# A change to a kernel

A Trainium2 kernel in raw Bass. Each change is traced through the code before it is run; then its result is given, and at the end why.

## The inputs

From the reference program:

~~~python
D_MODEL = 1024
BATCH = 1
SEQ = 512
DEPTH = 2
GRID_W = 64
CTX_LEN = 256
NORM_EPS = 1e-6
HEAD_DIM = D_MODEL // 16
GLA_HEADS = 4
GLA_DV = HEAD_DIM
GLA_DK = HEAD_DIM // 2
GLA_GATE_RANK = 16
GLA_TAU = 16.0
GLA_CHUNK = 64
NAT_HEADS = 4
NAT_DH = HEAD_DIM
NAT_WIN_R = 8
NAT_WIN_C = 16
DIFF_HEADS = 4
DIFF_DH = HEAD_DIM
Q_BLOCK = 128
ROPE_BASE = 10000.0
PEER_HEADS = 8
PEER_NKEYS = 128
PEER_EXPERTS = PEER_NKEYS * PEER_NKEYS
PEER_QDIM = 128
PEER_HALF = PEER_QDIM // 2
PEER_TOPK = 16
PEER_TOKEN_BLOCK = 128
GLA_WIDTH = GLA_HEADS * GLA_DV
NAT_WIDTH = NAT_HEADS * NAT_DH
DIFF_WIDTH = DIFF_HEADS * 2 * DIFF_DH
MIX_WIDTH = GLA_WIDTH + NAT_WIDTH + DIFF_WIDTH
PROJ_SIZES = (GLA_HEADS * GLA_DK, GLA_HEADS * GLA_DK, GLA_WIDTH, GLA_WIDTH, GLA_GATE_RANK, GLA_GATE_RANK,
              NAT_WIDTH, NAT_WIDTH, NAT_WIDTH, DIFF_WIDTH, DIFF_WIDTH, DIFF_WIDTH)
PROJ_WIDTH = sum(PROJ_SIZES)
kernel_name = "hybrid_gla_natten_diffattn_peer_dit"
def setup_inputs(seed: int = 0) -> dict:
    key = jax.random.key(seed)
    ks = jax.random.split(key, 21)
    D = D_MODEL
    def nrm(k, shape, s):
        return jax.random.normal(k, shape, jnp.float32) * s
    return {
        "x": nrm(ks[0], (BATCH, SEQ, D), 1.0),
        "c": nrm(ks[1], (BATCH, D), 1.0),
        "ctx": nrm(ks[2], (BATCH, CTX_LEN, D), 1.0),
        "c_ctx": nrm(ks[3], (D,), 1.0),
        "ada_w": nrm(ks[4], (DEPTH, D, 6 * D), 0.5 * D ** -0.5),
        "ada_b": nrm(ks[5], (DEPTH, 6 * D), 0.01),
        "norm1_g": 1.0 + nrm(ks[6], (DEPTH, D), 0.02),
        "norm2_g": 1.0 + nrm(ks[7], (DEPTH, D), 0.02),
        "w_in": nrm(ks[8], (DEPTH, D, PROJ_WIDTH), D ** -0.5),
        "gla_gate_up": nrm(ks[9], (DEPTH, 2, GLA_GATE_RANK, GLA_HEADS * GLA_DK), GLA_GATE_RANK ** -0.5),
        "gla_gate_b": 1.0 + nrm(ks[10], (DEPTH, 2, GLA_HEADS * GLA_DK), 0.1),
        "gla_norm_g": 1.0 + nrm(ks[11], (DEPTH, GLA_WIDTH), 0.02),
        "nat_rpb": nrm(ks[12], (DEPTH, NAT_HEADS, 2 * NAT_WIN_R - 1, 2 * NAT_WIN_C - 1), 0.1),
        "diff_lambda": nrm(ks[13], (DEPTH, 4, DIFF_DH), 0.1),
        "diff_norm_g": 1.0 + nrm(ks[14], (DEPTH, DIFF_WIDTH), 0.02),
        "w_out": nrm(ks[15], (DEPTH, MIX_WIDTH, D), MIX_WIDTH ** -0.5),
        "peer_wq": nrm(ks[16], (DEPTH, D, PEER_HEADS * PEER_QDIM), D ** -0.5),
        "peer_subkeys": nrm(ks[17], (DEPTH, 2, PEER_NKEYS, PEER_HALF), PEER_HALF ** -0.5),
        "peer_u": nrm(ks[18], (DEPTH, PEER_EXPERTS, D), D ** -0.5),
        "peer_v": nrm(ks[19], (DEPTH, PEER_EXPERTS, D), PEER_HEADS ** -0.5),
        "final_g": 1.0 + nrm(ks[20], (D,), 0.02),
    }
def setup_inputs(seed=0):
    import zlib
    import numpy as np
    out = dict(_drawn_inputs(seed))
    spreads = {}
    factors = {'ada_b': 3.184,
     'norm1_g': 5.821,
     'norm2_g': 15.387,
     'gla_gate_b': 5.074,
     'gla_norm_g': 8.0,
     'nat_rpb': 8.0,
     'diff_lambda': 5.866,
     'diff_norm_g': 37.867,
     'final_g': 8.747}
    for name, (base, spread) in spreads.items():
        noise = np.random.default_rng([zlib.crc32(name.encode()), seed]).standard_normal(out[name].shape)
        drawn = base * np.exp(spread * noise) if base else spread * noise
        out[name] = jnp.asarray(drawn.astype(out[name].dtype))
    for name, factor in factors.items():
        out[name] = (out[name] * factor).astype(out[name].dtype)
    return out
~~~

## The kernel

This version passes the check below. Parts that the changes do not touch are left out, as marked.

~~~python
from contextlib import ExitStack
from math import exp as _exp
import numpy as np
import concourse.bass as bass
from concourse import mybir
ALU = mybir.AluOpType
ACT = mybir.ActivationFunctionType
F32 = mybir.dt.float32
U8 = mybir.dt.uint8
U32 = mybir.dt.uint32
AX_X = mybir.AxisListType.X
P = 128
D = 1024
KD = D // P
# ... lines 15 to 25 left out
HEADS = 4
# ... lines 27 to 29 left out
NLEV = len(LEVELS) + 1
TAU = 16.0
PH, TOPK, NKEYS = 8, 16, 128
SLOTS = PH * TOPK
EXPERTS = NKEYS * NKEYS
RING = 8
NEG = -3.0e38
# ... lines 37 to 42 left out
    for a, pos in enumerate((t // GRID_W, t % GRID_W)):
# ... lines 44 to 50 left out
        same = j // (2 * s) == i // (2 * s)
# ... lines 52 to 58 left out
    iota = np.broadcast_to(np.arange(16, dtype=np.float32), (P, 16))
# ... lines 60 to 63 left out
class Stage:
    def __init__(self, nc, name):
        self.nc, self.name, self.sems, self.gathers, self.stack = nc, name, [], [], ExitStack()
    def sem(self, name):
        s = self.stack.enter_context(self.nc.semaphore(f"{self.name}_{name}"))
        self.sems.append(s)
        return s
    def sb(self, name, shape, dt=F32):
        return self.stack.enter_context(self.nc.sbuf_tensor(f"{self.name}_{name}", shape, dt))
    def ps(self, name, shape):
        return self.stack.enter_context(self.nc.psum_tensor(f"{self.name}_{name}", shape, F32))
    def __enter__(self):
        return self
    def __exit__(self, *e):
        if e[0] is None:
            with self.nc.Block() as block:
                @block.sync
                def _(sp):
                    for s in self.sems:
                        sp.sem_clear(s)
                if self.gathers:
                    @block.gpsimd
                    def _(pool):
                        pool.dma_reset()
# ... lines 88 to 100 stand in the diff
    return bass.AP(ap.tensor, ap.offset, [[0, n]] + [list(x) for x in ap.ap][-1:])
class Model:
    pass
def setup(nc, m):
    NC, RINGW = 12, 4
    with Stage(nc, "setup") as st:
        w = st.sb("ada", [P, RINGW, KD, 512])
        cond = st.sb("cond", [2 * KD, P])
        silu_rows = st.sb("silurows", [2 * KD, P])
        rows = st.sb("rows", [2, NC * 512])
        pad = st.sb("pad", [DEPTH * HEADS * 15, P])
        acc = st.ps("acc", [P, 4, 512])
        tr = st.ps("tr", [P, 512])
        consts, conds, biases, rpb = st.sem("consts"), st.sem("conds"), st.sem("biases"), st.sem("rpb")
        ada = [st.sem(f"ada{i}") for i in range(RINGW)]
        silu_ready, used, added = st.sem("silu"), st.sem("used"), st.sem("added")
# ... lines 117 to 173 left out
def norm_modulate(nc, m, l, gain, which, t0, HT, st, block, ht, rows_of, H=None, after=None, squares=True):
# ... lines 175 to 178 left out
    tr = st.ps("htr", [P, 2, 2, 512])
    rows, ssq, mean, root, inv = (st.sem(x) for x in ("mod_rows", "ssq", "mean", "root", "inv"))
    coef, hs, hb, trs, shifts = (st.sem(x) for x in ("coef", "hscaled", "h", "htr", "shifts"))
    ev0, ev1 = ht
    tiles = list(range(t0, NT))
# ... lines 184 to 259 left out
        acc = st.ps("acc", [P, BANKS, 512])
# ... lines 261 to 314 left out
        def sb(name, shape, dt=F32):
            return ctx.enter_context(nc.sbuf_tensor(name, shape, dt))
        m.X = sb("X", [P, NT, D])
        m.silu = sb("silu", [P, 2, KD])
# ... lines 319 to 321 left out
        m.ident = m.small[:, 0:P]
        m.block = m.small[:, P:P + 256]
        m.window = m.small[:, P + 256:P + 256 + GRID_W]
        m.iota = m.small[:, P + 256 + GRID_W:SMALL]
        m.ug = [ctx.enter_context(nc.semaphore(f"u_rows{i}")) for i in range(RING)]
        m.vg = [ctx.enter_context(nc.semaphore(f"v_rows{i}")) for i in range(RING)]
# ... lines 328 to 354 left out
def bcast(ap, at, n):
    dims = [list(x) for x in ap.ap]
    return bass.AP(ap.tensor, ap.offset, dims[:at] + [[0, n]] + dims[at:])
def stretch(ap, n):
    dims = [list(x) for x in ap.ap]
    assert dims[-1][1] == 1
    return bass.AP(ap.tensor, ap.offset, dims[:-1] + [[0, n]])
# ... lines 362 to 364 left out
    orders = [[0, 1, 2, 3, 4, 5], [1, 0, 5, 4, 3, 2]]
    with ExitStack() as ctx:
        def sb(name, shape):
            return ctx.enter_context(nc.sbuf_tensor(f"gla{l}_{name}", shape, F32))
        QT, KT = sb("QT", [P, TOK]), sb("KT", [P, TOK])
        B = sb("B", [P, 2, NT, P + 1])
        QW = sb("QW", [P, 2, TOK])
        S = sb("S", [P, 2, NT, 256])
        gla_gates(nc, m, l, PR, QT, KT, B, QW, S, orders)
        gla_scores(nc, m, l, t0, PR, Y, QT, KT, B, QW, S, orders)
def gla_gates(nc, m, l, PR, QT, KT, B, QW, S, orders):
    with Stage(nc, f"gates{l}") as st:
# ... lines 377 to 381 left out
        U = st.sb("U", [P, 2, 256])
        tr = st.ps("tr", [P, 2, 512])
        Z = st.ps("Z", [P, 2, 1024])
        acc = st.ps("acc", [P, 2, 512])
        small, btr, bready, trs, qk, evq, evk, evg, zs = (st.sem(x) for x in (
            "small", "btr", "bready", "trs", "qk", "evq", "evk", "evg", "zs"))
        lns, expd, expw, gs, minz, kw, ktr, kn, us, upd, chain, aux, args = (st.sem(x) for x in (
            "lns", "expd", "expw", "gs", "minz", "kw", "ktr", "kn", "us", "upd", "chain", "aux", "args"))
        zbs = st.sem("zbs")
        steps = [(d, n) for n in range(NT - 1) for d in range(2)]
        with nc.Block() as block:
# ... lines 393 to 433 left out
            def _(act):
# ... lines 435 to 451 left out
                    nc.scalar.activation(e3, first, ACT.Exp, scale=1.0 / TAU).then_inc(expw, 1)
                    nc.scalar.activation(g3, second, ACT.Exp, scale=1.0 / TAU).then_inc(expw, 1)
                    nc.scalar.activation(tot[:, d], B[:, d, :, P], ACT.Exp, scale=1.0 / TAU).then_inc(expd, 1)
                for i, (d, n) in enumerate(steps):
                    act.wait_ge(ktr, i + 1)
# ... lines 457 to 463 stand in the diff
                dve.wait_ge(btr, 1)
                nc.vector.tensor_copy(bcol[:], acc[:, 0, 0:2]).then_inc(bready, 1)
                for t in range(NT):
                    dve.wait_ge(trs, t + 1)
                    nc.vector.tensor_scalar(QT[:, t * P:(t + 1) * P], tr[:, t % 2, 0:P], 32 ** -0.5, None, ALU.mult).then_inc(evq, 1)
                    nc.vector.tensor_copy(GT[:, :, t * P:(t + 1) * P], tr[0:16, t % 2, 2 * P:4 * P].rearrange(
                        "p (d n) -> p d n", d=2)).then_inc(evg, 1)
                dve.wait_ge(bready, 1)
                for d in range(2):
                    dve.wait_ge(zs, d + 1)
                    nc.vector.tensor_scalar(g[:, d], Z[:, d, 0:TOK], bcol[:, d:d + 1], None, ALU.add).then_inc(zbs, 1)
                for d in range(2):
# ... lines 476 to 478 left out
                    for t in range(NT):
                        ins = nc.vector.tensor_tensor_scan(B[:, d, t, 1:P + 1], ones[:], g[:, d, t * P:(t + 1) * P], 0.0,
# ... lines 481 to 500 left out
def gla_scores(nc, m, l, t0, PR, Y, QT, KT, B, QW, S, orders):
    tiles = [(d, t) for d in range(2) for t in range(t0, NT)]
    n_dir = NT - t0
    BANKS = 6
    POOL_HEADS = 2
    with Stage(nc, f"glascore{l}") as st:
        levels = st.sb("levels", [P, NLEV, P])
        masks = st.sb("masks", [P, 2, NLEV, P], U8)
        K = st.sb("K", [P, 3, NLEV - 1, P])
        Q = st.sb("Q", [P, 2, NLEV, HEADS, P])
        A = st.sb("A", [P, 2, HEADS, P])
        sc = st.ps("sc", [P, BANKS, 512])
        O = st.ps("O", [P, 2, 512])
# ... lines 514 to 656 left out
def attention(nc, m, l, PR, Y, kind):
    diff = kind == "diff"
    maps = 2 if diff else 1
    last = l == DEPTH - 1
    CQ = 4 if diff else 2
# ... lines 662 to 670 left out
    with Stage(nc, f"{kind}{l}") as st:
        QT, KT = st.sb("QT", [P, CQ, 2, TOK]), st.sb("KT", [P, CQ, TOK])
        E = st.sb("E", [P, 2, maps, TOK])
        AT = st.sb("AT", [P, 2, TOK])
        stat = st.sb("stat", [P, 3, 16])
        S = st.ps("S", [P, 2, 1024])
        tr = st.ps("tr", [P, 2, 512])
        O = st.ps("O", [P, 2, 512])
        names = ("prep", "evq", "evk", "scores", "negs", "exps", "sums", "chain", "probs", "trs", "eva", "evb", "outs",
                 "oev")
        prep, evq, evk, scores, negs, exps, sums, chain, probs, trs, eva, evb, outs, oev = (st.sem(x) for x in names)
# ... lines 682 to 688 left out
        else:
# ... lines 690 to 697 left out
            g_gains, g_silus, g_chain, g_mean, g_root = (st.sem(x) for x in ("ggains", "gsilus", "gchain", "gmean", "groot"))
            rotary, biases, biased, pchain = st.sem("rotary"), st.sem("biases"), st.sem("biased"), st.sem("pchain")
        with nc.Block() as block:
            @block.sync
            def _(sp):
# ... lines 703 to 709 left out
                for half in range(2):
                    for h in range(HEADS):
                        src = bass.AP(row.tensor, (l * HEADS + h) * 15 * GRID_W * P + GRID_W - 1, [[P - 1, GRID_W], [GRID_W * P, 15], [1, GRID_W]])
                        sp.dma_start(bias[GRID_W * half:GRID_W * half + GRID_W, h, half:half + 15], src).then_inc(biases, 16)
            @block.gpsimd
# ... lines 715 to 721 stand in the diff
                    nc.gpsimd.tensor_tensor(b[:, h], b[:, h], bcast(m.window, 1, 14), ALU.add).then_inc(biased, 1)
                pool.wait_ge(rotary, 16)
                for t in range(CT, NT):
                    cos = bcast(rope[:, t - CT, 0:64], 1, 8)
                    sin = rope[:, t - CT, 64:128].rearrange("p (a h f) -> p a h f", a=2, h=2)
                    for c0 in (DQ, DK):
# ... lines 728 to 730 left out
                        for half in range(2):
                            src = x.rearrange("p (g a h f) -> p g a h f", g=8, a=2, h=2)[:, :, :, 1 - half]
                            dst = r2[:].rearrange("p (g a h f) -> p g a h f", g=8, a=2, h=2)[:, :, :, half]
                            ins = nc.gpsimd.tensor_tensor(dst, src, bcast(sin[:, :, half], 1, 8), ALU.mult)
# ... lines 735 to 737 left out
            def _(pe):
                for t in range(NT):
# ... lines 740 to 742 left out
                    for c in range(CQ):
                        mm = nc.tensor.transpose(S[:, t % 2, 512 + c * P:512 + (c + 1) * P], PR[:, t, k0 + c * P:k0 + (c + 1) * P], m.ident)
                    for c in range(CQ if t >= tq else 0):
                        mm = nc.tensor.transpose(S[:, t % 2, c * P:(c + 1) * P], PR[:, t, q0 + c * P:q0 + (c + 1) * P], m.ident)
# ... lines 747 to 789 left out
            def _(act):
# ... lines 791 to 831 left out
                for u in range(N):
# ... lines 833 to 838 left out
                    nc.scalar.activation(AT[:, u % 2, 0:n], tr[:, 0, 0:n], ACT.Copy).then_inc(eva, 1)
                    if diff and u >= 2:
                        final(u - 2)
                    if not diff and u == SILU_AT:
                        nc.scalar.activation(g_silu[:, tq:NT], PR[:, tq:NT, GR:GR + 256], ACT.Silu).then_inc(g_silus, 1)
                    if not diff and u == ROOT_AT:
                        act.wait_ge(g_mean, 1)
                        nc.scalar.activation(g_stat[:, 2, 0:n_out * HEADS], g_stat[:, 1, 0:n_out * HEADS], ACT.Sqrt).then_inc(g_root, 1)
                if diff:
                    final(N - 2)
# ... lines 849 to 855 stand in the diff
                    dve.wait_ge(prep, t + 1)
                    nc.vector.tensor_copy(KT[:, :, t * P:(t + 1) * P], S[:, t % 2, 512:512 + CQ * P].rearrange(
                        "p (c n) -> p c n", n=P)).then_inc(evk, 1)
                if diff:
                    dve.wait_ge(loads, 16)
                    nc.vector.tensor_tensor_reduce(out=sq[:, 0:64], in0=lam[:, 0], in1=lam[:, 1], scale=1.0, scalar=0.0,
                                                   op0=ALU.mult, op1=ALU.add, accum_out=lamv[:, 0:1])
                    nc.vector.tensor_tensor_reduce(out=sq[:, 64:128], in0=lam[:, 2], in1=lam[:, 3], scale=1.0, scalar=0.0,
                                                   op0=ALU.mult, op1=ALU.add, accum_out=lamv[:, 1:2]).then_inc(lams, 1)
# ... lines 865 to 884 left out
                def combine(u):
# ... lines 886 to 889 left out
                    if diff:
# ... lines 891 to 893 left out
                        nc.vector.scalar_tensor_tensor(out=E[:, s, 0, 0:nk], in0=E[:, s, 1, 0:nk], scalar=stat[:, r, 10:11],
                                                       in1=E[:, s, 0, 0:nk], op0=ALU.mult, op1=ALU.add).then_inc(probs, 1)
                    elif wide[u]:
                        link(nc.vector.tensor_tensor(stat[:, r, 6:7], stat[:, r, 4:5], stat[:, r, 5:6], ALU.add))
                        link(nc.vector.reciprocal(stat[:, r, 8:9], stat[:, r, 6:7]))
                    else:
                        link(nc.vector.reciprocal(stat[:, r, 8:9], stat[:, r, 4:5]))
                def final(u):
                    t, h = units[u]
# ... lines 903 to 909 stand in the diff
                        done(nc.vector.tensor_tensor(g_sq[:, tq:NT], o, o, ALU.mult))
                    elif step == 1:
                        done(nc.vector.tensor_reduce(g_stat[:, 0, 0:n], g_sq[:, tq:NT].rearrange("p t (h v) -> p (t h) v", v=64),
                                                     AX_X, ALU.add))
                    elif step == 2:
                        nc.vector.tensor_scalar(g_stat[:, 1, 0:n], g_stat[:, 0, 0:n], 1.0 / 64, EPS, ALU.mult, ALU.add).then_inc(g_mean, 1)
# ... lines 916 to 949 left out
def out_project(nc, m, l, t0, Y):
    tiles = list(range(t0, NT))
    n = len(tiles) * HEADS
    rstat = m.rstat
    with Stage(nc, f"out{l}") as st:
        w = st.sb("w", [P, KD, D])
        gate = st.sb("gate", [P, 2, D])
        YT = st.sb("YT", [P, KD, TOK])
        part = st.sb("part", [P, 2, 512])
        tr = st.ps("tr", [P, 2, 2, 512])
        acc = st.ps("acc", [P, 4, 512])
        gain, junk = st.sb("gain", [P, 512]), st.sb("junk", [P, D])
        squared = st.sem("squared")
        gains, means, roots, chain, normed = (st.sem(x) for x in ("gains", "means", "roots", "chain", "normed"))
        ws, gates, trs, ev0, ev1, prods, scaled, added = (st.sem(x) for x in (
            "w", "gates", "trs", "ev0", "ev1", "prods", "scaled", "added"))
        with nc.Block() as block:
# ... lines 967 to 973 left out
            def _(pe):
                for i, t in enumerate(tiles):
# ... lines 976 to 978 left out
                    for k in range(KD):
                        if k == KD // 2:
                            pe.wait_ge(normed, i + 1)
                        mm = nc.tensor.transpose(tr[:, i % 2, k // 4, (k % 4) * P:(k % 4 + 1) * P],
# ... lines 983 to 985 left out
                for i, t in enumerate(tiles):
                    pe.wait_ge(ev0, i + 1)
                    pe.wait_ge(ev1, i + 1)
                    for half in range(2):
# ... lines 990 to 992 left out
                        for k in range(KD):
                            mm = nc.tensor.matmul(acc[:, j % 4], YT[:, k, t * P:(t + 1) * P], w[:, k, half * 512:(half + 1) * 512],
# ... lines 995 to 997 left out
            def _(act):
                act.wait_ge(means, 1)
                nc.scalar.activation(rstat[:, 2, 0:n], rstat[:, 1, 0:n], ACT.Sqrt).then_inc(roots, 1)
                for i, t in enumerate(tiles):
                    act.wait_ge(trs, i + 1)
                    nc.scalar.activation(YT[:, 0:4, t * P:(t + 1) * P], tr[:, i % 2, 0].rearrange("p (k n) -> p k n", n=P),
                                         ACT.Copy).then_inc(ev0, 1)
                for i, t in enumerate(tiles):
                    act.wait_ge(added, 2 * i + 2)
                    if i:
                        act.wait_ge(squared, i)
# ... lines 1009 to 1015 stand in the diff
                dve.wait_ge(roots, 1)
                link(nc.vector.reciprocal(rstat[:, 3, 0:n], rstat[:, 2, 0:n]))
                def evacuate(i):
                    t = tiles[i]
                    dve.wait_ge(trs, i + 1)
                    nc.vector.tensor_copy(YT[:, 4:8, t * P:(t + 1) * P],
                                          tr[:, i % 2, 1].rearrange("p (k n) -> p k n", n=P)).then_inc(ev1, 1)
                for i, t in enumerate(tiles):
                    for h in range(HEADS):
                        o = Y[:, t, 512 + h * 128:640 + h * 128]
                        ins = nc.vector.scalar_tensor_tensor(out=o, in0=o, scalar=rstat[:, 3, i * HEADS + h:i * HEADS + h + 1],
# ... lines 1027 to 1048 left out
def finish(nc, m, out):
    with Stage(nc, "finish") as st:
        g, junk, stat, y = st.sb("g", [P, D]), st.sb("junk", [P, D]), st.sb("stat", [P, 4, LT]), st.sb("y", [P, LT, D])
        rows, ssq, mean, root, inv, ys, stored = (st.sem(x) for x in ("rows", "ssq", "mean", "root", "inv", "y", "stored"))
        with nc.Block() as block:
# ... lines 1054 to 1069 left out
            def _(dve):
# ... lines 1071 to 1076 left out
                for t in range(LT):
                    nc.vector.scalar_tensor_tensor(out=y[:, t], in0=m.X[:, CT + t], scalar=stat[:, 3, t:t + 1], in1=g[:],
                                                   op0=ALU.mult, op1=ALU.mult).then_inc(ys, 1)
def peer(nc, m, l, t0):
    with ExitStack() as ctx:
        def sb(name, shape, dt=F32):
            return ctx.enter_context(nc.sbuf_tensor(f"peer{l}_{name}", shape, dt))
        H = sb("H", [P, NT, D])
        QT = sb("QT", [P, PH, TOK])
        sub = sb("sub", [P, NKEYS])
        s = Model()
        s.QT, s.sub, s.H = QT, sub, H
        s.val, s.idx = sb("val", [P, 2, PH, TOPK]), sb("idx", [P, 2, PH, TOPK], U32)
# ... lines 1090 to 1096 stand in the diff
        with nc.sbuf_tensor(f"H2T{l}", [P, KD, TOK], F32) as HT:
            peer_queries(nc, m, l, t0, HT, s)
        s.turned = sb("turned", [P, 2, P], U32)
        s.dots, s.gelu, s.w = sb("dots", [P, 2, SLOTS]), sb("gelu", [P, SLOTS]), sb("w", [P, SLOTS])
        s.U, s.V = sb("U", [P, RING, D]), sb("V", [P, RING, D])
        s.spread = sb("spread", [P, P * 32])
        s.G, s.part_out = sb("G", [P, 2, D]), sb("partout", [P, D])
        if l + 1 < DEPTH:
            s.ada, s.rows = sb("ada", [P, KD, 256]), sb("adarows", [2, 512])
        peer_tiles(nc, m, l, t0, s)
def peer_queries(nc, m, l, t0, HT, s):
    spans = [(t0 * P, t0 * P + 256), (t0 * P + 256, TOK)]
    work = [(h, a, b) for a, b in spans for h in range(PH)]
    SEARCH_AT = [3, 7, 10, 12] if t0 == 0 else [3, 7, 11, 15]
    SOFT_AFTER = 13 if t0 == 0 else 15
    with Stage(nc, f"query{l}") as st:
        w = st.sb("w", [P, KD, D])
        rows = st.sb("rows", [NKEYS, 2, 64])
        scratch = st.sb("scratch", [P, 6, D])
        acc = st.ps("acc", [P, 2, 512])
        ps = st.ps("keys", [P, 2, 512])
        sems = search_sems(st)
        ws = [st.sem("w0"), st.sem("w1")]
        ht = st.sem("ht0"), st.sem("ht1")
        keys, trs, turned, prods = (st.sem(x) for x in ("keys", "trs", "turned", "prods"))
        with nc.Block() as block:
# ... lines 1123 to 1130 left out
            def _(pe):
                pe.wait_ge(keys, 16)
                nc.tensor.transpose(ps[:, 0, 0:NKEYS], rows[:].rearrange("n s d -> n (s d)"), m.ident).then_inc(trs, 1)
                for i, (h, a, b) in enumerate(work):
# ... lines 1135 to 1143 left out
                    if i >= 2:
                        pe.wait_ge(sems.queries, i - 1)
                    for k in range(KD):
                        mm = nc.tensor.matmul(acc[:, i % 2, 0:b - a], w[:, k, h * P:(h + 1) * P], HT[:, k, a:b],
                                              start=k == 0, stop=k == KD - 1)
                    mm.then_inc(prods, 1)
            @block.scalar
            def _(act):
                for i, (h, a, b) in enumerate(work):
                    act.wait_ge(prods, i + 1)
                    nc.scalar.activation(s.QT[:, h, a:b], acc[:, i % 2, 0:b - a], ACT.Copy).then_inc(sems.queries, 1)
                    if i == SOFT_AFTER:
# ... lines 1156 to 1167 stand in the diff
    for n in range(2 * step, 2 * step + 2):
# ... lines 1169 to 1235 stand in the diff
    T = len(tiles)
    GROUPS, GROUP = 32, 4
    RGROUPS = RING // GROUP
    u_rows, v_rows = (m.a[n].rearrange("l e d -> (l e) d") for n in ("peer_u", "peer_v"))
    more = l + 1 < DEPTH
# ... lines 1241 to 1248 stand in the diff
        ps = st.ps("keys", [P, 2, 512])
        tr = st.ps("tr", [P, 512])
        mod = st.ps("mod", [P, 512])
        sems = search_sems(st)
        ug, vg = m.ug, m.vg
        st.gathers = ug + vg
        dots, gelus, weights, sums, scaled, zeroed, gates = (st.sem(x) for x in (
            "dots", "gelus", "weights", "vsums", "scaled", "zeroed", "gates"))
        etr, wtr, turned, spread = (st.sem(x) for x in ("etr", "wtr", "turned", "spread"))
# ... lines 1258 to 1289 stand in the diff
                    sp.dma_start(s.G[:, stream], row_bcast(mod_row(m, l, stream, 5))).then_inc(gates, 16)
                if more:
                    w, b = m.ada_w[l + 1].rearrange("(k p) n -> p k n", p=P), m.ada_b[l + 1:l + 2]
                    for i in range(CHUNKS):
                        if i:
                            sp.wait_ge(modded, i)
                        sp.dma_start(s.ada[:], w[:, :, i * CW:(i + 1) * CW]).then_inc(adas, 16)
                        if i % 2 == 0:
                            if i:
                                sp.wait_ge(stored, 16 * (i // 2))
                            for row in range(2):
                                sp.dma_start(s.rows[row:row + 1], b[:, i * CW:(i + 2) * CW]).then_inc(rows_in, 16)
# ... lines 1302 to 1307 left out
            def _(act):
                act.wait_ge(zeroed, 1)
                for j in range(T + 1):
                    if j:
                        act.wait_ge(dots, SLOTS * j)
                        if j > 1:
                            act.wait_ge(weights, j - 1)
                        nc.scalar.activation(s.gelu[:], s.dots[:, (j - 1) % 2], ACT.Gelu_apprx_tanh).then_inc(gelus, 1)
                        act.wait_ge(wtr, j)
                        act.wait_ge(sums, GROUPS * (j - 1))
                        for g in range(GROUP):
                            place = bass.AP(s.spread[:].tensor, g * 32 * 32, [[P * 32, P], [33, 32]])
                            ins = nc.scalar.activation(place, tr[:, P + 32 * g:P + 32 * g + 32], ACT.Copy)
                        ins.then_inc(spread, 1)
                    if j + 1 < T:
# ... lines 1323 to 1368 stand in the diff
                        dve.wait_ge(gates, 16 * len(streams))
# ... lines 1370 to 1383 stand in the diff
                        nc.vector.tensor_tensor_reduce(out=s.U[:, n % RING], in0=s.U[:, n % RING], in1=s.H[:, tiles[j]],
                                                       scale=1.0, scalar=0.0, op0=ALU.mult, op1=ALU.add,
# ... lines 1386 to 1408 stand in the diff
    from concourse import mybir as _mybir
    from concourse.bass_utils import run_bass_kernel_spmd as _run
    nc = _bacc.Bacc("TRN2", target_bir_lowering=False, num_devices=1)
    arrays, args = {}, {}
    for name, a in list(inputs.items()) + list(shape_constants().items()):
        a = _np.ascontiguousarray(a)
        arrays[f"in_{name}_dram"] = a
        args[name] = nc.dram_tensor(f"in_{name}_dram", a.shape, _mybir.dt.from_np(a.dtype), kind="ExternalInput").ap()
# ... lines 1417 to 1420 left out
~~~

## The check

Each version is built for the chip and then run in the instruction-level simulator with its race detector on. The run must end, and the outputs must be finite and agree with the reference within bounds. A version can fail by a data race, a semaphore race, a deadlock, NaN or inf, wrong values, a read of memory that it has not written, or a refusal by the build. The simulator fills memory that was never written with NaN and refuses most reads of bytes that still belong to an earlier tile.

## Change 1, to the kernel above

~~~diff
--- before.py
+++ after.py
@@ -88,13 +88,17 @@
                         for s in self.gathers:
                             pool.sem_clear(s)
         self.stack.close()
-def linker(eng, sem):
-    count = [0]
-    def link(ins):
-        count[0] += 1
-        ins.then_inc(sem, 1)
-        eng.wait_ge(sem, count[0])
-    return link
+class Chain:
+    def __init__(self, eng, sem):
+        self.eng, self.sem, self.count = eng, sem, 0
+    def mark(self, ins):
+        self.count += 1
+        ins.then_inc(self.sem, 1)
+        return self.count
+    def hold(self, at):
+        self.eng.wait_ge(self.sem, at)
+    def __call__(self, ins):
+        self.hold(self.mark(ins))
 def load(eng, dst, src, sem):
     eng.dma_start(dst, src).then_inc(sem, 16)
 def row_bcast(ap, n=P):
@@ -457,7 +461,7 @@
                     nc.scalar.activation(KN[:, d, orders[d][n]], tr[:, i % 2, 0:P], ACT.Copy).then_inc(kn, 1)
             @block.vector
             def _(dve):
-                link = linker(dve, chain)
+                link = Chain(dve, chain)
                 nc.vector.memset(ones[:], 1.0)
                 nc.vector.memset(B[:, :, :, 0:1], 0.0)
                 link(nc.vector.memset(S[:, :, 0], 0.0))
@@ -715,7 +719,7 @@
             def _(pool):
                 if diff:
                     return
-                link = linker(pool, pchain)
+                link = Chain(pool, pchain)
                 pool.wait_ge(biases, 128)
                 b = bias[:, :, 1:15]
                 for h in range(HEADS):
@@ -849,7 +853,7 @@
                     final(N - 1)
             @block.vector
             def _(dve):
-                link = linker(dve, chain)
+                link = Chain(dve, chain)
                 nc.vector.memset(QT[64:128, :, 0], 0.0).then_inc(zeroed, 1)
                 nc.vector.memset(QT[0:64, :, 1], 0.0).then_inc(zeroed, 1)
                 for t in range(NT):
@@ -903,7 +907,7 @@
                     dve.wait_ge(outs, u + 1)
                     nc.vector.tensor_scalar(Y[:, t, y0 + h * dv:y0 + (h + 1) * dv], O[:, u % 2, 0:dv], stat[:, u % 3, 8:9],
                                             None, ALU.mult).then_inc(oev, 1)
-                done = None if diff else linker(dve, g_chain)
+                done = None if diff else Chain(dve, g_chain)
                 def gla_output(step):
                     o, n = Y[:, tq:NT, 0:256], n_out * HEADS
                     if step == 0:
@@ -1009,7 +1013,7 @@
                     nc.scalar.activation(junk[:], m.X[:, t], ACT.Square, accum_out=m.ssq[:, t:t + 1]).then_inc(squared, 1)
             @block.vector
             def _(dve):
-                link = linker(dve, chain)
+                link = Chain(dve, chain)
                 nc.vector.tensor_scalar(rstat[:, 1, 0:n], rstat[:, 0, 0:n], 1.0 / 128, EPS, ALU.mult, ALU.add).then_inc(means, 1)
                 dve.wait_ge(gains, 16)
                 link(nc.vector.tensor_scalar(gain[:], gain[:], 1.0 - lam_init(l), None, ALU.mult))
@@ -1090,7 +1094,7 @@
         s.top, s.pos = sb("top", [P, PH, TOPK]), sb("pos", [P, PH, TOPK], U32)
         s.rest, s.cand = sb("rest", [P, 2, NKEYS]), sb("cand", [P, 256])
         s.idxf, s.part, s.partf = sb("idxf", [P, 2, PH, TOPK]), sb("part", [P, 2, SLOTS], U32), sb("partf", [P, 2, SLOTS])
-        s.hot, s.sel = sb("hot", [P, SLOTS, TOPK]), sb("sel", [P, 3, SLOTS])
+        s.hot, s.sel = sb("hot", [P, SLOTS // 2, TOPK]), sb("sel", [P, 3, SLOTS])
         s.soft, s.sums = sb("soft", [P, SLOTS]), sb("sums", [P, 2, PH])
         s.chosen, s.expert, s.gate = sb("chosen", [P, 2, SLOTS]), sb("expert", [P, 2, SLOTS], U32), sb("gate", [P, 2, SLOTS])
         s.iota = m.iota
@@ -1156,12 +1160,14 @@
                         softmax_exp(nc, act, s, sems, 0)
             @block.vector
             def _(dve):
-                link = linker(dve, sems.chain)
+                link = Chain(dve, sems.chain)
                 dve.wait_ge(trs, 1)
                 nc.vector.tensor_copy(s.sub[:], ps[:, 0, 0:NKEYS]).then_inc(turned, 1)
-                for h in range(PH):
-                    search(nc, dve, link, s, sems, ps, h)
-                select(nc, dve, link, s, sems, l, 0, 0)
+                for _ in retrieve(nc, dve, link, s, sems, ps, l, 0, 0):
+                    pass
+def key_place(ps, n, half):
+    at = (n % 2 * 2 + half) * NKEYS
+    return ps[:, n // 2 % 2, at:at + NKEYS]
 def key_scores(nc, pe, s, sems, ps, step, queries):
     if step:
         pe.wait_ge(sems.searched, 2 * step)
@@ -1169,67 +1175,107 @@
         h = n % PH
         for half in range(2):
             rows = slice(64 * half, 64 * half + 64)
-            mm = nc.tensor.matmul(ps[:, half, n % 2 * NKEYS:(n % 2 + 1) * NKEYS], queries[rows, h],
+            mm = nc.tensor.matmul(key_place(ps, n, half), queries[rows, h],
                                   s.sub[rows], start=True, stop=True)
     mm.then_inc(sems.keyed, 1)
 def search(nc, dve, link, s, sems, ps, n):
     h = n % PH
     dve.wait_ge(sems.keyed, n // 2 + 1)
-    cols = slice(n % 2 * NKEYS, (n % 2 + 1) * NKEYS)
     val, idx = s.val[:, :, h], s.idx[:, :, h]
+    score = [key_place(ps, n, half) for half in range(2)]
     for half in range(2):
-        ins = nc.vector.max(val[:, half, 0:8], ps[:, half, cols])
-    link(ins)
+        ins = nc.vector.max(val[:, half, 0:8], score[half])
+    at = link.mark(ins)
+    yield
+    link.hold(at)
     for half in range(2):
-        nc.vector.max_index(idx[:, half, 0:8], val[:, half, 0:8], ps[:, half, cols])
-        ins = nc.vector.match_replace(s.rest[:, half], val[:, half, 0:8], ps[:, half, cols], NEG)
+        nc.vector.max_index(idx[:, half, 0:8], val[:, half, 0:8], score[half])
+        ins = nc.vector.match_replace(s.rest[:, half], val[:, half, 0:8], score[half], NEG)
     ins.then_inc(sems.searched, 1)
+    yield
     dve.wait_ge(sems.searched, n + 1)
     for half in range(2):
         ins = nc.vector.max(val[:, half, 8:16], s.rest[:, half])
-    link(ins)
+    at = link.mark(ins)
+    yield
+    link.hold(at)
     for half in range(2):
         nc.vector.max_index(idx[:, half, 8:16], val[:, half, 8:16], s.rest[:, half])
     cand = s.cand[:].rearrange("p (i j) -> p i j", j=TOPK)
-    link(nc.vector.tensor_tensor(cand, stretch(val[:, 0].rearrange("p (i o) -> p i o", o=1), TOPK), bcast(val[:, 1], 1, TOPK), ALU.add))
+    at = link.mark(nc.vector.tensor_tensor(cand, stretch(val[:, 0].rearrange("p (i o) -> p i o", o=1), TOPK),
+                                           bcast(val[:, 1], 1, TOPK), ALU.add))
+    yield
+    link.hold(at)
     top, pos, rest = s.top[:, h], s.pos[:, h], s.rest[:].rearrange("p a b -> p (a b)")
-    link(nc.vector.max(top[:, 0:8], s.cand[:]))
+    at = link.mark(nc.vector.max(top[:, 0:8], s.cand[:]))
+    yield
+    link.hold(at)
     nc.vector.max_index(pos[:, 0:8], top[:, 0:8], s.cand[:])
-    link(nc.vector.match_replace(rest, top[:, 0:8], s.cand[:], NEG))
-    link(nc.vector.max(top[:, 8:16], rest))
-    link(nc.vector.max_index(pos[:, 8:16], top[:, 8:16], rest))
+    at = link.mark(nc.vector.match_replace(rest, top[:, 0:8], s.cand[:], NEG))
+    yield
+    link.hold(at)
+    at = link.mark(nc.vector.max(top[:, 8:16], rest))
+    yield
+    link.hold(at)
+    at = link.mark(nc.vector.max_index(pos[:, 8:16], top[:, 8:16], rest))
+    yield
+    link.hold(at)
 def select(nc, dve, link, s, sems, l, j, place):
     largest = s.top[:, :, 0:1]
     nc.vector.tensor_tensor(s.soft[:].rearrange("p (h k) -> p h k", k=TOPK), s.top[:], stretch(largest, TOPK),
                             ALU.subtract).then_inc(sems.shifted, 1)
     pos = s.pos[:].rearrange("p h k -> p (h k)")
     nc.vector.tensor_scalar(s.part[:, 0], pos, 4, None, ALU.logical_shift_right)
-    nc.vector.tensor_scalar(s.part[:, 1], pos, 15, None, ALU.bitwise_and)
-    link(nc.vector.tensor_copy(s.idxf[:], s.idx[:]))
-    link(nc.vector.tensor_copy(s.partf[:], s.part[:]))
+    at = link.mark(nc.vector.tensor_scalar(s.part[:, 1], pos, 15, None, ALU.bitwise_and))
+    yield
+    link.hold(at)
+    nc.vector.tensor_copy(s.idxf[:], s.idx[:])
+    at = link.mark(nc.vector.tensor_copy(s.partf[:], s.part[:]))
+    yield
+    HH = PH // 2
     for half in range(2):
-        link(nc.vector.tensor_tensor(s.hot[:], stretch(s.partf[:, half].rearrange("p (n o) -> p n o", o=1), TOPK),
-                                     bcast(s.iota, 1, SLOTS), ALU.is_equal))
-        hot = s.hot[:].rearrange("p (h k) j -> p h k j", h=PH)
-        link(nc.vector.tensor_tensor(hot, hot, bcast(s.idxf[:, half], 2, TOPK), ALU.mult))
-        link(nc.vector.tensor_reduce(s.sel[:, half], s.hot[:], AX_X, ALU.add))
-    link(nc.vector.scalar_tensor_tensor(out=s.sel[:, 2], in0=s.sel[:, 0], scalar=float(NKEYS), in1=s.sel[:, 1],
-                                        op0=ALU.mult, op1=ALU.add))
-    link(nc.vector.tensor_scalar(s.chosen[:, place], s.sel[:, 2], float(l * EXPERTS), None, ALU.add))
+        for a in range(0, PH, HH):
+            heads = slice(a * TOPK, (a + HH) * TOPK)
+            link.hold(at)
+            at = link.mark(nc.vector.tensor_tensor(s.hot[:], stretch(s.partf[:, half, heads].rearrange("p (n o) -> p n o", o=1), TOPK),
+                                                   bcast(s.iota, 1, HH * TOPK), ALU.is_equal))
+            yield
+            link.hold(at)
+            hot = s.hot[:].rearrange("p (h k) j -> p h k j", h=HH)
+            at = link.mark(nc.vector.tensor_tensor(hot, hot, bcast(s.idxf[:, half, a:a + HH], 2, TOPK), ALU.mult))
+            yield
+            link.hold(at)
+            at = link.mark(nc.vector.tensor_reduce(s.sel[:, half, heads], s.hot[:], AX_X, ALU.add))
+            yield
+    link.hold(at)
+    at = link.mark(nc.vector.scalar_tensor_tensor(out=s.sel[:, 2], in0=s.sel[:, 0], scalar=float(NKEYS), in1=s.sel[:, 1],
+                                                  op0=ALU.mult, op1=ALU.add))
+    yield
+    link.hold(at)
+    at = link.mark(nc.vector.tensor_scalar(s.chosen[:, place], s.sel[:, 2], float(l * EXPERTS), None, ALU.add))
     dve.wait_ge(sems.soft, j + 1)
     soft = s.soft[:].rearrange("p (h k) -> p h k", k=TOPK)
-    link(nc.vector.tensor_reduce(s.sums[:, 0], soft, AX_X, ALU.add))
-    link(nc.vector.reciprocal(s.sums[:, 1], s.sums[:, 0]))
-    link(nc.vector.tensor_tensor(s.gate[:, place].rearrange("p (h k) -> p h k", k=TOPK), soft,
-                                 stretch(s.sums[:, 1].rearrange("p (h o) -> p h o", o=1), TOPK), ALU.mult))
+    also = link.mark(nc.vector.tensor_reduce(s.sums[:, 0], soft, AX_X, ALU.add))
+    yield
+    link.hold(at)
     nc.vector.tensor_copy(s.expert[:, place], s.chosen[:, place]).then_inc(sems.chosen, 1)
+    link.hold(also)
+    at = link.mark(nc.vector.reciprocal(s.sums[:, 1], s.sums[:, 0]))
+    yield
+    link.hold(at)
+    nc.vector.tensor_tensor(s.gate[:, place].rearrange("p (h k) -> p h k", k=TOPK), soft,
+                            stretch(s.sums[:, 1].rearrange("p (h o) -> p h o", o=1), TOPK), ALU.mult).then_inc(sems.gated, 1)
+def retrieve(nc, dve, link, s, sems, ps, l, j, place):
+    for h in range(PH):
+        yield from search(nc, dve, link, s, sems, ps, PH * j + h)
+    yield from select(nc, dve, link, s, sems, l, j, place)
 def softmax_exp(nc, act, s, sems, j):
     act.wait_ge(sems.shifted, j + 1)
     nc.scalar.activation(s.soft[:], s.soft[:], ACT.Exp).then_inc(sems.soft, 1)
 def search_sems(st):
     sems = Model()
-    sems.queries, sems.keyed, sems.searched, sems.shifted, sems.soft, sems.chosen, sems.chain = (
-        st.sem(x) for x in ("queries", "keyed", "searched", "shifted", "soft", "chosen", "chain"))
+    sems.queries, sems.keyed, sems.searched, sems.shifted, sems.soft, sems.chosen, sems.gated, sems.chain = (
+        st.sem(x) for x in ("queries", "keyed", "searched", "shifted", "soft", "chosen", "gated", "chain"))
     return sems
 def peer_tiles(nc, m, l, t0, s):
     tiles = list(range(t0, NT))
@@ -1241,8 +1287,13 @@
     CW = 256
     CHUNKS = 6 * D // CW
     MOD_AT, MOD_ADD = [4, 10, 16, 22], [56, 104]
-    STEP_AT, SEARCH_AT, SELECT_AT = [0, 6, 12, 18], [10 + 11 * h for h in range(PH)], 100
-    EXPERTS_AT, WEIGHTS_AT, OUT_AT = 8, 5, 16
+    STEP_AT, SIDE_AT = [0, 4, 8, 12], 8
+    EXPERTS_AT, WEIGHTS_AT, WTR_AT = 9, 2, 1
+    LAG = 16
+    OUT_AT, TURNED_AT = LAG + 12, 48
+    U_ALL, V_ALL = T * SLOTS, T * SLOTS
+    FIRST_V = SLOTS + LAG
+    TAIL = U_ALL - FIRST_V
     streams = [0, 1] if t0 < CT else [0]
     with Stage(nc, f"tile{l}") as st:
         acc = st.ps("acc", [P, 2, 2, 512])
@@ -1258,32 +1309,45 @@
         adas, rows_in, modded, added, stored = (st.sem(x) for x in ("adas", "rowsin", "modded", "added", "stored"))
         def token(k):
             return 32 * (k % GROUP) + k // GROUP
+        def v_slot(v):
+            if v < TAIL:
+                return s.V[:, v % RING], vg[v % RING], 16 * (v // RING + 1)
+            q = v - TAIL
+            if q % (2 * RING) < RING:
+                return s.V[:, q % RING], vg[q % RING], 16 * (TAIL // RING + q // (2 * RING) + 1)
+            return s.U[:, q % RING], ug[q % RING], 16 * (U_ALL // RING + q // (2 * RING) + 1)
         with nc.Block() as block:
             @block.gpsimd
             def _(pool):
-                for j in range(T + 1):
-                    if j == 0:
+                for n in range(FIRST_V + V_ALL):
+                    j, k = n // SLOTS, n % SLOTS
+                    if n == 2 * RING:
                         nc.gpsimd.memset(s.spread[:], 0.0).then_inc(zeroed, 1)
-                    if 0 < j < T:
-                        pool.wait_ge(sems.chosen, j)
-                    if j:
-                        pool.wait_ge(turned, j)
-                    for k in range(SLOTS):
-                        if j < T:
-                            n = j * SLOTS + k
-                            if n >= RING:
-                                pool.wait_ge(dots, n - RING + 1)
-                            pool.indirect_dma_start(s.U[:, n % RING], None, u_rows, bass.IndirectOffsetOnAxis(
-                                ap=s.expert[:, j % 2, k:k + 1], axis=0)).then_inc(ug[n % RING], 16)
-                        if j:
-                            n = (j - 1) * SLOTS + k
-                            if n >= RING and n % GROUP == 0:
-                                pool.wait_ge(sums, n // GROUP - RGROUPS + 1)
-                            e = token(k)
-                            pool.indirect_dma_start(s.V[:, n % RING], None, v_rows, bass.IndirectOffsetOnAxis(
-                                ap=s.turned[:, (j - 1) % 2, e:e + 1], axis=0)).then_inc(vg[n % RING], 16)
-                for done in ug + vg:
-                    pool.wait_ge(done, 16 * (T * SLOTS // RING))
+                    if n < U_ALL:
+                        if j and k == 0:
+                            pool.wait_ge(sems.chosen, j)
+                        if n >= RING:
+                            pool.wait_ge(dots, n - RING + 1)
+                        pool.indirect_dma_start(s.U[:, n % RING], None, u_rows, bass.IndirectOffsetOnAxis(
+                            ap=s.expert[:, j % 2, k:k + 1], axis=0)).then_inc(ug[n % RING], 16)
+                    v = n - FIRST_V
+                    if v >= 0:
+                        i, e = v // SLOTS, token(v % SLOTS)
+                        if v % SLOTS == 0:
+                            pool.wait_ge(turned, i + 1)
+                        if v % GROUP == 0:
+                            if TAIL + RING <= v < TAIL + 2 * RING:
+                                pool.wait_ge(dots, U_ALL - RING + v % RING + GROUP)
+                            elif v >= TAIL + 2 * RING:
+                                pool.wait_ge(sums, v // GROUP - 2 * RGROUPS + 1)
+                            elif v >= RING:
+                                pool.wait_ge(sums, v // GROUP - RGROUPS + 1)
+                        place, done, _ = v_slot(v)
+                        pool.indirect_dma_start(place, None, v_rows, bass.IndirectOffsetOnAxis(
+                            ap=s.turned[:, i % 2, e:e + 1], axis=0)).then_inc(done, 16)
+                for v in range(V_ALL - 2 * RING, V_ALL):
+                    _, done, count = v_slot(v)
+                    pool.wait_ge(done, count)
             @block.sync
             def _(sp):
                 for stream in streams:
@@ -1323,46 +1387,52 @@
                         softmax_exp(nc, act, s, sems, j)
             @block.tensor
             def _(pe):
-                for j in range(T + 1):
-                    if j:
+                for G in range((FIRST_V + V_ALL) // GROUP):
+                    j, g = G // GROUPS, G % GROUPS
+                    if j + 1 < T and g in STEP_AT:
+                        i = STEP_AT.index(g)
+                        queries = s.QT[:, :, tiles[j + 1] * P:(tiles[j + 1] + 1) * P]
+                        key_scores(nc, pe, s, sems, ps, 4 * j + i, queries)
+                    if more and j < CHUNKS // 4 and g in MOD_AT:
+                        i = 4 * j + MOD_AT.index(g)
+                        pe.wait_ge(adas, 16 * (i + 1))
+                        if i >= 2 and i % 2 == 0:
+                            pe.wait_ge(added, i // 2)
+                        for k in range(KD):
+                            mm = nc.tensor.matmul(mod[0:2, i % 2 * CW:i % 2 * CW + CW], m.silu[:, :, k], s.ada[:, k],
+                                                  start=k == 0, stop=k == KD - 1)
+                        mm.then_inc(modded, 1)
+                    if 0 < j <= T and g == WTR_AT:
                         pe.wait_ge(weights, j)
-                        pe.wait_ge(turned, min(j, T))
+                        pe.wait_ge(turned, j)
+                        if j > 1:
+                            pe.wait_ge(spread, j - 1)
                         nc.tensor.transpose(tr[:, P:2 * P], s.w[:], m.ident).then_inc(wtr, 1)
-                        pe.wait_ge(spread, j)
-                    for g in range(GROUPS):
-                        if j + 1 < T and g in STEP_AT:
-                            i = STEP_AT.index(g)
-                            queries = s.QT[:, :, tiles[j + 1] * P:(tiles[j + 1] + 1) * P]
-                            key_scores(nc, pe, s, sems, ps, 4 * j + i, queries)
-                        if more and j < CHUNKS // 4 and g in MOD_AT:
-                            i = 4 * j + MOD_AT.index(g)
-                            pe.wait_ge(adas, 16 * (i + 1))
-                            if i >= 2 and i % 2 == 0:
-                                pe.wait_ge(added, i // 2)
-                            for k in range(KD):
-                                mm = nc.tensor.matmul(mod[0:2, i % 2 * CW:i % 2 * CW + CW], m.silu[:, :, k], s.ada[:, k],
-                                                      start=k == 0, stop=k == KD - 1)
-                            mm.then_inc(modded, 1)
-                        if j < T and g == EXPERTS_AT:
-                            if j:
-                                pe.wait_ge(sems.chosen, j)
-                            nc.tensor.transpose(tr[:, 0:P], s.chosen[:, j % 2], m.ident).then_inc(etr, 1)
+                    if j < T and g == EXPERTS_AT:
                         if j:
-                            if g == 0 and j >= 3:
-                                pe.wait_ge(scaled, j - 2)
-                            for i in range(GROUP):
-                                n = (j - 1) * SLOTS + g * GROUP + i
-                                pe.wait_ge(vg[n % RING], 16 * (n // RING + 1))
-                            for half in range(2):
-                                for i in range(GROUP):
-                                    n, e = (j - 1) * SLOTS + g * GROUP + i, 32 * i + g
-                                    mm = nc.tensor.matmul(acc[32 * i:32 * i + 32, (j - 1) % 2, half], s.spread[:, e * 32:e * 32 + 32],
-                                                          s.V[:, n % RING, 512 * half:512 * half + 512],
-                                                          start=g == 0, stop=g == GROUPS - 1)
-                            mm.then_inc(sums, 1)
+                            pe.wait_ge(sems.chosen, j)
+                            pe.wait_ge(spread, j)
+                        nc.tensor.transpose(tr[:, 0:P], s.chosen[:, j % 2], m.ident).then_inc(etr, 1)
+                    V = G - FIRST_V // GROUP
+                    if V >= 0:
+                        i, g = V // GROUPS, V % GROUPS
+                        if g == 0:
+                            pe.wait_ge(spread, i + 1)
+                            if i >= 2:
+                                pe.wait_ge(scaled, i - 1)
+                        for c in range(GROUP):
+                            _, done, count = v_slot(V * GROUP + c)
+                            pe.wait_ge(done, count)
+                        for half in range(2):
+                            for c in range(GROUP):
+                                e = 32 * c + g
+                                mm = nc.tensor.matmul(acc[32 * c:32 * c + 32, i % 2, half], s.spread[:, e * 32:e * 32 + 32],
+                                                      v_slot(V * GROUP + c)[0][:, 512 * half:512 * half + 512],
+                                                      start=g == 0, stop=g == GROUPS - 1)
+                        mm.then_inc(sums, 1)
             @block.vector
             def _(dve):
-                link = linker(dve, sems.chain)
+                link = Chain(dve, sems.chain)
                 def add_out(j):
                     dve.wait_ge(sums, GROUPS * (j + 1))
                     if j == 0:
@@ -1370,14 +1440,18 @@
                     stream = 1 if tiles[j] < CT else 0
                     nc.vector.tensor_tensor(s.part_out[:], acc[:, j % 2].rearrange("p a b -> p (a b)"), s.G[:, stream],
                                             ALU.mult).then_inc(scaled, 1)
+                    yield
                     dve.wait_ge(scaled, j + 1)
                     link(nc.vector.tensor_tensor(m.X[:, tiles[j]], m.X[:, tiles[j]], s.part_out[:], ALU.add))
                 def weigh(j):
                     dve.wait_ge(gelus, j + 1)
                     if j:
+                        dve.wait_ge(sems.gated, j)
                         dve.wait_ge(wtr, j)
                     nc.vector.tensor_tensor(s.w[:], s.gate[:, j % 2], s.gelu[:], ALU.mult).then_inc(weights, 1)
                 for j in range(T):
+                    finding = retrieve(nc, dve, link, s, sems, ps, l, j, (j + 1) % 2) if j + 1 < T else iter(())
+                    adding = add_out(j - 2) if j >= 2 else iter(())
                     for k in range(SLOTS):
                         n = j * SLOTS + k
                         dve.wait_ge(ug[n % RING], 16 * (n // RING + 1))
@@ -1386,23 +1460,22 @@
                                                        accum_out=s.dots[:, j % 2, k:k + 1]).then_inc(dots, 1)
                         if j and k == WEIGHTS_AT:
                             weigh(j - 1)
-                        if j >= 2 and k == OUT_AT:
-                            add_out(j - 2)
-                        if k == 4 * EXPERTS_AT + 8:
+                        if k in (OUT_AT, OUT_AT + 2):
+                            next(adding, None)
+                        elif k == TURNED_AT:
                             dve.wait_ge(etr, j + 1)
                             nc.vector.tensor_copy(s.turned[:, j % 2], tr[:, 0:P]).then_inc(turned, 1)
-                        if j + 1 < T and k in SEARCH_AT:
-                            search(nc, dve, link, s, sems, ps, PH * j + SEARCH_AT.index(k))
-                        if j + 1 < T and k == SELECT_AT:
-                            select(nc, dve, link, s, sems, l, j, (j + 1) % 2)
+                        elif k >= SIDE_AT:
+                            next(finding, None)
                         if more and k in MOD_ADD:
                             i = 2 * j + MOD_ADD.index(k)
                             dve.wait_ge(modded, 2 * (i + 1))
                             dve.wait_ge(rows_in, 32 * (i + 1))
                             nc.vector.tensor_tensor(s.rows[:], s.rows[:], mod[0:2], ALU.add).then_inc(added, 1)
                 weigh(T - 1)
-                add_out(T - 2)
-                add_out(T - 1)
+                for j in (T - 2, T - 1):
+                    for _ in add_out(j):
+                        pass
 def kernel(**inputs):
     import numpy as _np
     import concourse.bacc as _bacc
~~~

### Trace

1. Hunks in order.
 - `linker` becomes class `Chain` with `mark`, `hold` and `__call__`. It touches only the chain semaphores, and five call sites in other stages are renamed.
 - `s.hot` shrinks from [P,128,16] to [P,64,16].
 - The query stage drives a generator, `retrieve`.
 - `key_place` moves key scores within the two banks of `ps`.
 - `search` and `select` yield between links, and `sems.gated` is new.
 - New constants: LAG 16, FIRST_V 144, TAIL.
 - Pool: one loop over n, with U gathers, V gathers 144 later, and the tail V gathers also using `s.U`/`ug`.
 - PE: one loop over G, with V group G-36.
 - DVE: side work is spread by `next`.

2. Chain. `__call__` is `self.hold(self.mark(ins))`, the old behaviour. With `mark` and a later `hold(at)`, `add_out` may raise the count in between, but `at` is then only a smaller threshold and all increments come from one FIFO engine. Closed.

3. Hot buffer. With HH=4, `heads` covers 64 slots, `partf[:, half, heads]` stretches to [P,64,16], and `bcast(s.idxf[:, half, a:a + HH], 2, TOPK)` gives [P,4,16,16], matching `hot`. The next `is_equal` overwrites `hot` only after `link.hold(at)` on the reduce. `idxf` is unmarked, but the later `partf` copy is marked and VectorE is strict FIFO. Space falls by 4 KiB. Closed.

4. Does the generator finish in one tile? `search` yields 8 times, so 64 for 8 heads. `select` yields 2+12+1+1+1=17. That is 81 yields, so 82 calls. Slots k=8..127 without 28, 30 and 48 give 117. Call 82 lands at k=92. Pool needs `chosen` only at n=128(j+1). `weigh(j)` waits `sems.gated` ≥ j, and the retrieval for tile j ran in tile j-1, so the count is right; tile 0's gate comes from the query stage. Closed.

5. V slots. For T=6, U_ALL=768 and TAIL=624; for T=4, 512 and 368. Both TAILs divide by 8. Case T=6:
 - v=623 uses V slot 7 at 16·78.
 - v=624 (q=0) uses V slot 0 at 16·79.
 - v=632 (q=8) uses U slot 0 at 16·97, after 96 U gathers per slot.
 - v=640 (q=16) uses V slot 0 at 16·80.
 - The last, v=767 (q=143), uses U slot 7 at 16·105.

 Each threshold equals the number of gathers so far on that semaphore. The final pool wait covers 16 gathers, one per slot of both rings, before `dma_reset`.

6. Overwrites in those slots. Ordinary V waits sums ≥ v/4-1, so group v/4-2 (8 earlier) is done. v=632 waits dots ≥ 768-8+0+4=764, freeing U slots 0..3; v=636 waits 768. From v=640 it waits sums ≥ v/4-3, so the group 16 earlier is done. Closed by those three branches.

7. `turned` reuse. DVE rewrites `turned[:, j%2]` at k=48 after `etr` j+1. Tile j-2's last gather is v=128j-129, group 32j-33. PE emits that etr at G=32j+9, after waiting the gathers of groups to 32j-28. The index reads are finished by then.

8. `tr` bank. The wtr transpose at G=32j+1 waits turned j and spread j-1; the etr at G=32j+9 waits spread j. ScalarE's read follows wtr and VectorE's follows etr, so no two engines meet in the bank. `spread` is rewritten after sums ≥ 32(j-1), reached at G=32j+3, and the first group of tile j-1 at G=32j+4 waits spread j. Closed.

9. Cycle check, middle tile.
 - Head 2 waits for key step 1 at call 17, k=24. Its PE point G=32j+4 needs V groups to 32j-33, gathered by n=128j+15, needing dots 128j+8. Met.
 - DVE k=48 needs U 128j+48. The pool's preceding V wait is sums ≥ 32j-26, i.e. group 32j-27, done at G=32j+9 behind an etr that needs only chosen j and spread j. Met.
 - Step 3 at G=32j+12 needs searched of head 5, call 42, k=52. U 128j+52 needs group 32j-26, done at G=32j+10. Met.
 - k=59 waits that step, which needs only k=52.
 - The modulation add at k=104 needs G=32j+22, whose V gathers need dots ≤ 128j+80; U 128j+104 needs group 32j-13 at G=32j+23, which waits on nothing later.

10. Start and end. `zeroed` comes at n=16, needing dots 8; the first search starts at k=8 and needs nothing from ScalarE. At the end G reaches 32T+35; `0 < j <= T and g == WTR_AT` fires at G=32T+1 after `weigh(T - 1)`. `add_out(T-3)` runs inside tile T-1, which meets `scaled` ≥ T-2 for the last V tile. Closed.

11. Accumulator banks. Tile i+2 starts on `acc[:, i%2]` only after scaled ≥ i+1. Each column tile keeps its own quadrant, and `start=g == 0` clears only its bank × quadrant. Banks: 4+2+1+1=8.

12. Key bank. `key_place` puts step s in bank s%2, at columns (n%2·2+half)·128. Writer and reader agree, and the next step still waits searched ≥ 2·step, so VectorE never reads while PE writes. But is PE against PE safe? The halves use `rows = slice(64 * half, 64 * half + 64)`, row tiles at 0 and 64, and formerly had separate banks. Now four matmuls alternating row tiles write one bank with no wait. The Trainium skill's PSUM page says different row tiles may not access one bank at once and measured error 1004. That is a genuine chip hazard. The addresses are disjoint, each matmul is start and stop at once so no sum is lost, and the TensorE page has matmuls start and end in program order. Whether the race detector treats same-queue row tiles as a bank conflict is not settled by the printed lines. This stays open.

13. Interleaved `search` hazards. `rest` is rewritten after the marked `cand` add that follows its `max_index`; `cand` and `pos` are held before the next head. `soft` is read after `sems.soft`, and `expert` is written after the held `chosen`. Its old readers ended when DVE waited `ug`. Closed.

14. Weighing. Pipeline counts, slots and waits all close. The riskiest new access is the first tail gathers into `s.U`, over slots that VectorE worked on, closed by `pool.wait_ge(dots, U_ALL - RING + v % RING + GROUP)`. The one live doubt is two row tiles sharing a key bank, which would be a bank conflict (B) if checked. The in-order queue makes a clean run the likelier forecast.

Verdict before the run: it passes the check (chance of passing: 66 in 100).

### Result

The version failed with a data race.

~~~text
PsumBankConflict: PSUM bank conflict (core 0): PE WRITE(query0_keys) and the earlier PE WRITE(query0_keys) both use PSUM bank 2, partitions 0-31, and nothing orders them: the earlier instruction is PE instruction #1544 and engine PE is only synchronized with PE instructions through #1535. PSUM collision: two Tensor Engine matmuls from different row tiles (stationary operands at SBUF partitions 0 and 64, tiling mode 64x128) write the same PSUM bank quadrant (partitions 0-127 and 0-127) without ordering. The PE array runs different row tiles of one tiling mode concurrently; on trn2 this is NRT error 1004 (PSUM_COLLISION) at 4 or more fp32 columns per matmul and silently wrong sums at 1-2 columns.
Prior Instruction I-5216 :  PE Matmult wait:S[query0_queries]>=2 out=[dt.float32@query0_keys_set:[[1024, 128], [1, 128]]] in=[dt.float32@peer0_sub_set:[[128, 64], [1, 128]], dt.float32@peer0_QT_set:[[6144, 64], [1, 128]]] start_tensor_calc=True stop_tensor_calc=True tile_size=(64, 128) tile_position=(0, 0) 
Current Instruction I-5217 :  PE Matmult out=[dt.float32@query0_keys_set+128:[[1024, 128], [1, 128]]] in=[dt.float32@peer0_sub_set+8192:[[128, 64], [1, 128]], dt.float32@peer0_QT_set+393216:[[6144, 64], [1, 128]]] start_tensor_calc=True stop_tensor_calc=True tile_size=(64, 128) tile_position=(64, 0) 
~~~

## Trying a fix

Step 12 left this open. In query0_keys, I-5216 and I-5217, from SBUF partitions 0 and 64, share PSUM bank 2 at column offsets 0 and 128. `key_place` set it off; each `half` needs its own bank, in the helper that writer and reader share.

~~~diff
--- before.py
+++ after.py
@@ -1167,6 +1167,6 @@
                     pass
 def key_place(ps, n, half):
-    at = (n % 2 * 2 + half) * NKEYS
-    return ps[:, n // 2 % 2, at:at + NKEYS]
+    at = n % 4 * NKEYS
+    return ps[:, half, at:at + NKEYS]
 def key_scores(nc, pe, s, sems, ps, step, queries):
     if step:
~~~

Each bank now takes key scores from one row tile only, as before the change, while successive steps still alternate columns. Four places of 128 fp32 fill exactly one bank, so space is unchanged. VectorE's reads of both banks end before the next step through `searched`. The main risk is a second fault in `peer_tiles`, hidden because the run stopped in the query stage; the counts recomputed for its waits close. Chance of passing: 82 in 100.

The patched version passed the check.

The run confirms that one bank per `half` removes the conflict and that nothing else in the check fails behind it; the patched version was not run on a chip. It cures the fault without adding a wait. It gives up the change's placing of successive steps in different banks and lets them alternate columns instead. The words "still alternate columns" above are wrong: in change 1 successive steps used the same columns of two banks, and before it the same columns of the same banks. The existing `searched` wait already separates steps. `key_scores` and `search` both take their address from `key_place`, so no second place needs mending.

## Why change 1 failed

The Trainium skill's PSUM page gives the rule: different row tiles may not access one PSUM bank at the same time, and software must order them. Before the change, `ps[:, half, n % 2 * NKEYS:(n % 2 + 1) * NKEYS]` gave each row tile its own bank, and the two heads of a step shared a bank only within one row tile. A chip would be harmed: each matmul writes 128 columns, and the page measured the error at 4 or more.

The trace in hindsight. Step 12 reached the exact place and the exact rule, called it "a genuine chip hazard", and then weighed it down: "the TensorE page has matmuls start and end in program order". Start order and end order do not keep two matmuls apart in time. The Trainium skill's TensorE page also shows row tiles starting about 4 ns apart and running together, which is the purpose of row tiling. The remarks that the columns are disjoint and that no sum is lost do not help either, since a collision is judged by bank and quadrant.

The check runs the race detector, so a hazard that the PSUM page measured as an error should have decided the forecast. The step instead left open whether the detector looks at row tiles, and step 14 turned that doubt into a likely pass. The slot counts, yield counts and thresholds of steps 4 to 6 come out the same on recount, and the patched version's run found no fault in the waits of steps 7 to 10. Step 11's remark on column tiles holds, because column tiles in different quadrants may share a bank.

To carry over. When a change moves matmul outputs between PSUM banks, list for each bank and quadrant the start partitions of the stationary operands whose matmuls write it: two different row tiles of one tiling mode with no wait or explicit drain between them are a conflict, even at disjoint columns and on one in-order queue.
